# A change to a kernel

A Trainium2 kernel in raw Bass. Each change is traced through the code before it is run; then its result is given, and at the end why.

## The inputs

From the reference program:

~~~python
D_MODEL = 1024
BATCH = 1
SEQ = 1024
DEPTH = 1
GRID_W = 64
CTX_LEN = 256
EPS = 1e-6
DA_HEADS = 4
DA_D = 64
DA_DV = 2 * DA_D
ROPE_AXIS_DIM = DA_D // 2
ROPE_THETA = 10000.0
Q_BLOCK = 128
GDN_HEADS = 4
GDN_DK = 128
GDN_DV = 128
CONV_K = 3
CHUNK = 64
N_EXPERTS = 16
EXPERT_FF = 1024
CAP_FACTOR = 2
DA_QK = DA_HEADS * 2 * DA_D
DA_V = DA_HEADS * DA_DV
GDN_QK = GDN_HEADS * GDN_DK
GDN_V = GDN_HEADS * GDN_DV
GDN_QKV = 2 * GDN_QK + GDN_V
GDN_AB = 2 * 2 * GDN_HEADS
D_MIX = DA_V + GDN_V
IN_SPLIT_POINTS = (DA_QK, 2 * DA_QK, 2 * DA_QK + DA_V, 2 * DA_QK + DA_V + GDN_QKV, 2 * DA_QK + DA_V + GDN_QKV + GDN_V)
IN_COLS = 2 * DA_QK + DA_V + GDN_QKV + GDN_V + GDN_AB
SSM_WIDTH = D_MODEL // 2
SSM_GROUP = 16
SSM_GROUPS = SSM_WIDTH // SSM_GROUP
SSM_STATE = 64
N_HEADS = 8
HEAD_DIM = 64
ATTN_WIDTH = N_HEADS * HEAD_DIM
KV_DIM = HEAD_DIM
IDX_HEADS = 4
IDX_DIM = 64
INDEX_TOPK = 256
N_BRANCH = 2
D_FF = -(-8 * D_MODEL // (3 * 256)) * 256
RMS_EPS = 1e-6
DT_MIN = 1e-3
def setup_inputs(seed=0):
    out = dict(first_inputs(seed))
    for name, value in second_inputs(seed + 1).items():
        if name != "x":
            out[name + "_2"] = value
    return out
def setup_inputs(seed=0):
    import zlib
    import numpy as np
    out = dict(_drawn_inputs(seed))
    spreads = {}
    factors = {'b_mod': 3.756,
     'norm1_g': 3.579,
     'gdn_norm_g': 4.614,
     'lam_q1': 6.201,
     'lam_k1': 2.882,
     'lam_q2': 8.0,
     'lam_k2': 5.76,
     'da_subln_g': 4.333,
     'norm2_g': 4.183,
     'norm1_g_2': 5.786,
     'A_re_2': 64.0,
     'A_im_2': 33.184,
     'log_dt_2': 35.656,
     'B_re_2': 47.48,
     'B_im_2': 47.736,
     'C_re_2': 45.928,
     'C_im_2': 47.12,
     'b_glu_2': 48.995,
     'q_norm_g_2': 8.0,
     'k_norm_g_2': 8.0,
     'idx_k_norm_g_2': 8.0,
     'norm2_g_2': 3.576}
    for name, (base, spread) in spreads.items():
        noise = np.random.default_rng([zlib.crc32(name.encode()), seed]).standard_normal(out[name].shape)
        drawn = base * np.exp(spread * noise) if base else spread * noise
        out[name] = jnp.asarray(drawn.astype(out[name].dtype))
    for name, factor in factors.items():
        out[name] = (out[name] * factor).astype(out[name].dtype)
    return out
~~~

## The kernel

This version passes the check below. Parts that the changes do not touch are left out, as marked.

~~~python
from contextlib import ExitStack
import numpy as np
import concourse.bass as bass
from concourse import mybir
F32 = mybir.dt.float32
U32 = mybir.dt.uint32
I32 = mybir.dt.int32
I32 = mybir.dt.int32
ALU = mybir.AluOpType
ACT = mybir.ActivationFunctionType
AX = mybir.AxisListType.X
P = 128
D = 1024
KD = D // P
L = 1024
LC = 256
LA = LC + L
TC, TL, TA = LC // P, L // P, LA // P
# ... lines 19 to 23 left out
SG, SP, SN = 32, 16, 64
CH = 8
# ... lines 26 to 57 left out
class Arena:
    def __init__(self, tensor, words):
        self.tensor, self.words, self.used = tensor, words, {}
    def take(self, name, *shape, high=False):
        n = int(np.prod(shape))
        if high:
            at = self.words - n
            for a, b in sorted(self.used.values(), reverse=True):
                if b <= at:
                    break
                at = min(at, a - n)
        else:
            at = 0
            for a, b in sorted(self.used.values()):
                if at + n <= a:
                    break
                at = max(at, b)
        assert at >= 0 and at + n <= self.words, f"{name}: {at + n} of {self.words} words"
        assert name not in self.used, name
        self.used[name] = (at, at + n)
        v = self.tensor[:, at:at + n]
        if len(shape) > 1:
            axes = [f"a{i}" for i in range(len(shape))]
            v = v.rearrange(f"p ({' '.join(axes)}) -> p {' '.join(axes)}", **dict(zip(axes[:-1], shape)))
        return v
    def give(self, *names):
        for name in names:
            del self.used[name]
class Steps:
    def __init__(self, eng, sem, base=0):
        self.eng, self.sem, self.n = eng, sem, base
# ... lines 89 to 98 left out
def stage_entry(e):
    nc, A, ps = e.nc, e.arena, e.ps
# ... lines 101 to 108 left out
    junk, junk2 = A.take("junk", D), A.take("junk2", D)
    ss = A.take("ss", TA)
# ... lines 111 to 114 left out
    s_w, s_x = [e.sem(f"en_w{i}") for i in range(4)], [e.sem(f"en_x{i}") for i in range(TA)]
# ... lines 116 to 118 left out
    bank = lambda t, half: (5 + 2 * t + half) % 8
    s_w3 = e.sem("en_w3b")
    e.s_damm = e.keep_sem("dap_mm")
    with nc.Block() as block:
# ... lines 123 to 149 left out
        def _(pe):
            pe.wait_ge(s_silu, 1)
            def turned(t):
                pe.wait_ge(s_xn, t + 1)
                if t == 1:
                    pe.wait_ge(s_row, 1)
                elif t == 3:
                    pe.wait_ge(s_mod, 1)
                elif t >= 4:
                    pe.wait_ge(s_eva, t - 3)
                    pe.wait_ge(s_evd, t - 3)
                for k in range(KD):
                    last = nc.tensor.transpose(ps[:, bank(t, k // 4), (k % 4) * P:(k % 4 + 1) * P], xa[:, t, k * P:(k + 1) * P], e.ident)
                last.then_inc(s_tr, 1)
# ... lines 164 to 188 left out
        def _(act):
# ... lines 190 to 201 left out
            def root(t):
                act.wait_ge(s_rs, t + 1)
                nc.scalar.activation(ss[:, t:t + 1], ss[:, t:t + 1], ACT.Sqrt).then_inc(s_rt, 1)
# ... lines 205 to 259 left out
def stage_da_project(e):
    nc, A = e.nc, e.arena
# ... lines 262 to 284 left out
    first = {c: min(i for i, t in enumerate(tasks) if t[1] == c) for c in range(3)}
# ... lines 286 to 289 left out
    with nc.Block() as block:
# ... lines 291 to 311 left out
        def _(pe):
# ... lines 313 to 317 left out
            done = 0
# ... lines 319 to 401 left out
def stage_da(e):
    nc, A, ps = e.nc, e.arena, e.ps
# ... lines 404 to 408 left out
    o, ss, lamv, sub = e.o_da, e.ss_da, e.lamv, e.sub
# ... lines 410 to 425 left out
    with nc.Block() as block:
# ... lines 427 to 440 left out
        def _(pe):
# ... lines 442 to 453 left out
            def turn(i, g):
                if g == 0:
                    pe.wait_ge(s_comb, i + 1)
                    if i:
                        pe.wait_ge(s_aT, 2 * i)
                elif g == 1:
                    pe.wait_ge(s_aT0, i + 1)
                else:
                    pe.wait_ge(s_aT, 2 * i + 1)
                for j in GROUPS[g]:
                    ins = nc.tensor.transpose(ps[:, 6, (j % 4) * P:(j % 4 + 1) * P], pr[:, i % SLOTS, 0, j * P:(j + 1) * P], e.ident)
                ins.then_inc(s_tr, 1)
# ... lines 466 to 487 left out
        def _(act):
# ... lines 489 to 501 left out
            def squares(i):
                t, h = steps[i]
                act.wait_ge(s_o, i + 1)
                if i >= 2:
                    act.wait_ge(s_sq, i - 1)
                nc.scalar.activation(sq[:, i % 2], o[:, t, h * P:(h + 1) * P], ACT.Square, accum_out=ss[:, t, h:h + 1]).then_inc(s_sq, 1)
# ... lines 508 to 561 left out
def stage_gdn_project(e):
    nc, A = e.nc, e.arena
# ... lines 564 to 585 left out
    V = lambda b, sh: (xc[:, b, sh:sh + LC], xc[:, b, LC + 2 + sh:LC + 2 + sh + L])
# ... lines 587 to 591 left out
    o, ss, sub = e.o_da, e.ss_da, e.sub
# ... lines 593 to 600 left out
    first = lambda m, r: r == (0 if m >= GH else 1)
# ... lines 602 to 605 left out
    with nc.Block() as block:
# ... lines 607 to 627 left out
        def _(pe):
# ... lines 629 to 646 left out
            def logits(t):
                if t == 0:
                    pe.wait_ge(s_abw, 16)
                for k in range(KD):
                    ins = nc.tensor.matmul(e.ps[:, 4, 16 * t:16 * t + 16], e.hT[:, k, t * P:(t + 1) * P], wab[:, k], start=(k == 0), stop=(k == KD - 1))
                ins.then_inc(s_ab, 1)
# ... lines 653 to 657 left out
            def rows():
# ... lines 659 to 703 left out
        def _(act):
# ... lines 705 to 717 left out
            def root(i):
                n = ranges[norms[i][1]][1]
                act.wait_ge(s_ss, i + 1)
                if i >= NI:
                    act.wait_ge(s_nrm, i - NI + 1)
                nc.scalar.activation(inv[:, i % NI, 0:n], e.ps[:, 6 + i % 2, 0:n], ACT.Sqrt, bias=e.eps[:, 0:1]).then_inc(s_ln, 1)
# ... lines 724 to 845 left out
def stage_gdn(e):
    nc, A, ps = e.nc, e.arena, e.ps
    Y = A.take("f_Y", 2, TA, GH, P)
# ... lines 849 to 864 left out
    S = A.take("f_state", 2, 2, GH, P)
# ... lines 866 to 870 left out
    e.w_o = A.tensor[:, A.words - KD * D:A.words].rearrange("p (k n) -> p k n", n=D)
    e.s_wo = e.keep_sem("or_wo")
# ... lines 873 to 875 left out
    blk_d, inv_d, invt_d = (nc.dram_tensor(f"gd_{n}", (3, P, 1024), F32).ap() for n in ("blk", "inv", "invt"))
# ... lines 877 to 879 left out
    bank = lambda i: ps[:, i, :].rearrange("p (h n) -> p h n", h=GH)
# ... lines 881 to 892 left out
    turned, kt_tr = e.sem("gd_turned"), both("kttr")
# ... lines 894 to 906 left out
    with nc.Block() as block:
        @block.sync
        def _(sp):
# ... lines 910 to 948 left out
            def inverses_in(g):
                lo, hi = groups[g]
                sp.wait_ge(inv_st[g], 32)
                for d in range(2):
                    straight, turn = (inv_d, invt_d) if d == 0 else (invt_d, inv_d)
# ... lines 954 to 1175 left out
        def _(act):
# ... lines 1177 to 1203 left out
            def gate_out(g):
# ... lines 1205 to 1207 left out
                nc.scalar.activation(go[:, g % 2], ps[:, 6 + g % 2, :], ACT.Copy).then_inc(gate_ev, 1)
# ... lines 1209 to 1223 left out
            for s in range(TA):
# ... lines 1225 to 1228 left out
                for d in range(2):
                    act.wait_ge(u_mm[d], s + 1)
                    nc.scalar.activation(U[:, d], bank(d), ACT.Copy).then_inc(u_in[d], 1)
# ... lines 1232 to 1240 left out
                if lat and s in firsts[0]:
                    for d in range(2):
                        act.wait_ge(o_mm[d], s - TC + 1)
                        nc.scalar.activation(og(chunk[d][s] - TC), bank(2 + d), ACT.Copy).then_inc(o_ev[d], 1)
# ... lines 1245 to 1250 left out
        def _(dve):
            TT = nc.vector.tensor_tensor
            step, pst = Steps(dve, own), Steps(dve, pstep)
            def turn(g):
                lo, hi = groups[g]
                if g >= 1:
                    dve.wait_ge(blk_st[g - 1], 128)
                dve.wait_ge(nb, 2 * hi)
                for b in range(4):
                    ins = nc.vector.transpose(TB[q32(b), 0:GH * (hi - lo)].rearrange("p u c -> p (u c)"),
                                              Y[q32(b), 1, lo:hi, :, q32(b)].rearrange("p s h c -> p (s h) c"))
                ins.then_inc(turned, 1)
# ... lines 1263 to 1282 left out
            for n, (d, s, c) in enumerate(unit):
                dve.wait_ge(dec, n + 1)
                dve.wait_ge(kk_mm, n + 1)
                nc.vector.scalar_tensor_tensor(out=Y[:, d, s], in0=bank(4 + n % 2), scalar=-1.0, in1=GR[:, n % 4],
                                               op0=ALU.mult, op1=ALU.mult).then_inc(nb, 1)
                if (n + 1) % 8 == 0:
                    turn(n // 8)
# ... lines 1290 to 1294 left out
            turn(2)
# ... lines 1296 to 1306 left out
            for s in range(TA):
                lat = s >= TC
                for d in range(2):
                    c = chunk[d][s]
                    dve.wait_ge(r_mm[d], s + 1)
                    TT(KT[:, eg_slot(s, d)], e.gvt[:, c].rearrange("p (h n) -> p h n", h=GH), bank(d), ALU.subtract).then_inc(r_in[d], 1)
# ... lines 1313 to 1333 left out
    A.give("f_rows", "f_bk0", "f_bk1", "f_bt", "f_tb", "f_tmp", "f_ptmp", "f_xta", "f_xtb", "f_go", "f_eg", "f_kt", "f_kd", "f_u", "f_state", "f_gs", "f_p5", "f_p6",
           "g_small", "gqT", "gkT", "gvt")
def stage_gdn_out(e):
    nc, A = e.nc, e.arena
    e.catB = A.take("catB", GH, L)
    gate = A.take("gate", GH, L)
    gn = A.take("gdn_norm", 1)
    e.rows, e.g2 = A.take("rows", 4, D), A.take("norm2", D)
    e.w_r, e.s_wr = A.take("w_r", KD, NE), e.keep_sem("or_wr")
    A.take("w_o", KD, D, high=True)
    assert A.used["w_o"][1] == A.words
    e.s_rows2, e.s_g2 = e.keep_sem("go_rows"), e.keep_sem("go_g2")
    sq = A.take("gsq", 2, GH * GD)
    ss = A.take("gss", TL, GH)
    s_in, s_gate, s_sq, s_ss, s_rt, s_own, s_y, s_tr, s_silu, s_ev = (
        e.sem(f"go_{n}") for n in ("in", "gate", "sq", "ss", "rt", "own", "y", "tr", "silu", "ev"))
    h4 = lambda v: v.rearrange("p (h n) -> p h n", h=GH)
    with nc.Block() as block:
        @block.sync
        def _(sp):
            sp.dma_start(gate, e.gate_dram.rearrange("h p n -> p h n")).then_inc(s_gate, 16)
            with nc.allow_non_contiguous_dma("gain by channel"):
                sp.dma_start(gn, e.in_["gdn_norm_g"][0].rearrange("(p a) -> p a", a=1)).then_inc(s_in, 16)
            sp.dma_start(e.w_o[:, 4:], e.in_["w_out"][0].rearrange("(k p) n -> p k n", p=P)[:, 4:]).then_inc(e.s_wo, 16)
            for i in range(2):
                sp.wait_ge(e.s_rowst[i], 64)
            sp.dma_start(e.rows, e.rows_dram.partition_broadcast(P)).then_inc(e.s_rows2, 16)
            sp.dma_start(e.g2, broadcast_rows(e.in_["norm2_g"][0])).then_inc(e.s_g2, 16)
            sp.dma_start(e.w_r, e.in_["w_router"][0].rearrange("(k p) n -> p k n", p=P)).then_inc(e.s_wr, 16)
        @block.scalar
        def _(act):
# ... lines 1365 to 1371 left out
            for h in range(GH):
                nc.scalar.activation(gate[:, h], gate[:, h], ACT.Silu).then_inc(s_silu, 1)
        @block.vector
        def _(dve):
# ... lines 1376 to 1386 left out
            def gated(t):
                dve.wait_ge(s_tr, t + 1)
                tok = slice(t * P, (t + 1) * P)
                nc.vector.scalar_tensor_tensor(out=e.catB[:, :, tok], in0=h4(e.ps[:, 4 + t % 4, :]), scalar=gn[:, 0:1], in1=gate[:, :, tok],
# ... lines 1391 to 1399 left out
        def _(pe):
            def turn(t):
                pe.wait_ge(s_y, t + 1)
                if t >= 4:
                    pe.wait_ge(s_ev, t - 3)
                for h in range(GH):
                    ins = nc.tensor.transpose(e.ps[:, 4 + t % 4, h * P:(h + 1) * P], e.og(t)[:, h * P:(h + 1) * P], e.ident)
                ins.then_inc(s_tr, 1)
            def first_half(t, j):
                for k in range(4):
                    nc.tensor.matmul(e.ps[:, 2 * t + j, :], e.catA[:, k, t * P:(t + 1) * P], e.w_o[:, k, j * 512:(j + 1) * 512], start=(k == 0), stop=(k == 3))
            pe.wait_ge(e.s_wo, 16)
# ... lines 1412 to 1414 left out
            turn(0)
            turn(1)
            first_half(1, 1)
            for t in range(2, TL):
                turn(t)
    A.give("gate", "gdn_norm", "gsq", "gss", "f_Y")
def stage_out_router(e):
    nc, A, ps = e.nc, e.arena, e.ps
    e.affT = A.take("affT", L // 2, high=True)
    x1 = A.take("x1", TL, D)
    w = e.w_o
    xr = A.take("x_ring", 2, D)
    wr, s_w = e.w_r, e.s_wr
    h2 = A.take("h2", 2, D)
    h2T = A.take("h2T", 2, KD, P)
    junk = A.take("junk", D)
# ... lines 1431 to 1442 stand in the diff
        @block.sync
        def _(sp):
            for t in range(TL):
                if t >= 2:
                    sp.wait_ge(s_x1, 2 * (t - 1))
                sp.dma_start(xr[:, t % 2], e.in_["x"][0, t * P:(t + 1) * P, :]).then_inc(s_x[t % 2], 16)
        @block.gpsimd
        def _(pool):
            pool.wait_ge(e.s_rows2, 16)
            pool.wait_ge(e.s_g2, 16)
            nc.gpsimd.tensor_tensor(e.rows[:, 2], e.rows[:, 2], e.g2, ALU.mult).then_inc(s_gain, 1)
            for t in range(TL + 1):
                if t < TL:
                    pool.wait_ge(s_x1, 2 * (t + 1))
                    pool.dma_start(e.x_dram[t * P:(t + 1) * P, :], x1[:, t]).then_inc(s_xst, 16)
                if t:
                    pool.wait_ge(s_h2, t)
                    pool.dma_start(e.h_dram[(t - 1) * P:t * P, :], h2[:, (t - 1) % 2]).then_inc(s_hst[(t - 1) % 2], 16)
# ... lines 1461 to 1464 left out
        def _(pe):
            def turn(t):
                pe.wait_ge(s_h2, t + 1)
                if t:
                    pe.wait_ge(s_hT, t)
                for k in range(KD):
                    ins = nc.tensor.transpose(ps[:, 4 + k // 4, (k % 4) * P:(k % 4 + 1) * P], h2[:, t % 2, k * P:(k + 1) * P], e.ident)
                ins.then_inc(s_tr, 1)
            def logits(t):
                pe.wait_ge(s_hT, t + 1)
                if t == 0:
                    pe.wait_ge(s_w, 16)
# ... lines 1477 to 1495 stand in the diff
            for q in range(4):
                ins = nc.tensor.transpose(ps[0:2 * NE, 7, q * P:(q + 1) * P], pr[:, 2 * q:2 * q + 2].rearrange("p a n -> p (a n)"), e.ident)
            ins.then_inc(s_at, 1)
        @block.scalar
        def _(act):
            def squares(t):
                act.wait_ge(s_x1, 2 * (t + 1))
                if t:
                    act.wait_ge(s_sq, t)
                nc.scalar.activation(junk, x1[:, t], ACT.Square, accum_out=ss[:, t:t + 1]).then_inc(s_sq, 1)
            def root(t):
                act.wait_ge(s_var, t + 1)
                nc.scalar.activation(ss[:, t:t + 1], ss[:, t:t + 1], ACT.Sqrt).then_inc(s_rt, 1)
            def turned(t):
                act.wait_ge(s_tr, t + 1)
# ... lines 1511 to 1521 stand in the diff
        @block.vector
        def _(dve):
            step = Steps(dve, s_own)
            def residual(t):
                if t == 0:
                    dve.wait_ge(e.s_rows2, 16)
                for j in range(2):
                    c = slice(512 * j, 512 * j + 512)
                    dve.wait_ge(s_mm, 2 * t + j + 1)
                    nc.vector.tensor_tensor(x1[:, t, c], ps[:, 2 * (t % 2) + j, :], e.rows[:, 0, c], ALU.mult).then_inc(s_x1a, 1)
                    dve.wait_ge(s_x1a, 2 * t + j + 1)
                    if j == 0:
                        dve.wait_ge(s_x[t % 2], 16 * (t // 2 + 1))
                    nc.vector.tensor_tensor(x1[:, t, c], x1[:, t, c], xr[:, t % 2, c], ALU.add).then_inc(s_x1, 1)
            def spread(t):
                v = ss[:, t:t + 1]
                dve.wait_ge(s_sq, t + 1)
                step(nc.vector.tensor_scalar(v, v, 1.0 / D, EPS, ALU.mult, ALU.add))
                nc.vector.reciprocal(v, v).then_inc(s_var, 1)
            def modulated(t):
                b = t % 2
                dve.wait_ge(s_rt, t + 1)
                if t == 0:
                    dve.wait_ge(s_gain, 1)
                if t >= 2:
                    dve.wait_ge(s_hst[b], 16 * (t // 2))
# ... lines 1548 to 1557 stand in the diff
            step(nc.vector.tensor_reduce(sm[:, 0], lg, AX, ALU.max))
            nc.vector.tensor_tensor(pr, lg, all_(sm[:, 0]), ALU.subtract).then_inc(s_mx, 1)
            dve.wait_ge(s_ex, 1)
            step(nc.vector.tensor_reduce(sm[:, 1], pr, AX, ALU.add))
            step(nc.vector.reciprocal(sm[:, 2], sm[:, 1]))
# ... lines 1563 to 1569 stand in the diff
    e.gateT, e.idxT = A.take("gateT", NE), A.take("idxT", NE)
    H = 2 * NE
    names = ("gate", "up", "down")
    e.W = {n: A.take("w_" + n, 2, 4, FF) for n in names}
    val = A.take("val", CAP)
    idx = A.take("idx", CAP)
    idf = A.take("idxf", CAP)
    back = A.take("back", 2, CAP)
    both = A.take("both", 4, NE)
    s_max, s_idx, s_rep, s_f, s_tr, s_own = (e.sem(f"ch_{n}") for n in ("max", "idx", "rep", "f", "tr", "own"))
    idx_u = idx.bitcast(U32)
    e.s_we = {n: [e.keep_sem(f"ex_{n}{i}") for i in range(2)] for n in names}
    with nc.Block() as block:
# ... lines 1583 to 1589 left out
        def _(dve):
            step = Steps(dve, s_own)
            a = e.affT[0:H, :]
            for r in range(CAP // 8):
                s8 = slice(8 * r, 8 * r + 8)
# ... lines 1595 to 1610 left out
            step(nc.vector.tensor_tensor(d, low_i, i0, ALU.subtract))
# ... lines 1612 to 1623 left out
    A.give("val", "idx", "idxf", "back", "both", "affT")
def stage_experts(e):
    nc, A, ps = e.nc, e.arena, e.ps
    names = ("gate", "up", "down")
    W, s_w = e.W, e.s_we
    TG, TU = (A.take(f"w_sums_{n}", 3, 4, 512, high=True) for n in ("gate", "up"))
    xe = A.take("xe", D)
    xT = A.take("xT", 2, KD, P)
    SA = A.take("x_sums", 3, 4, 64)
    C = A.take("products", 3, 512)
    um = A.take("up_moved", 512)
    y = A.take("y", D)
    hT = A.take("hidT", KD, P)
    hid = e.rows[:, 0]
    e.x_out = A.tensor[:, A.words - TL * D:A.words].rearrange("p (t n) -> p t n", n=D)
# ... lines 1639 to 1642 left out
    s_k1, s_k5, s_u1, s_u2, s_c22, s_c12, s_c21 = (e.sem(f"ex_{n}") for n in ("k1", "k5", "u1", "u2", "c22", "c12", "c21"))
# ... lines 1644 to 1647 left out
    T = {"gate": TG, "up": TU}
    c12, c21, c22 = C[:, 0], C[:, 1], C[:, 2]
    lo, hi = slice(0, 64), slice(64, 128)
    a11, a12, a21, a22 = (lambda i, k0=k0, r=r: xT[:, i % 2, k0:k0 + 4, r] for k0, r in ((0, lo), (4, lo), (0, hi), (4, hi)))
    S1, S2, S4 = (SA[:, j] for j in range(3))
    X, Y, Z, V = range(4)
    src = {n: e.in_["w_" + n][0].rearrange("e (p k) n -> e p k n", k=KD) for n in names}
    J, AR, AI, DT = SG // 2, 0, 1, 2
    e.s_small = e.keep_sem("st_in")
    g = lambda n: e.in_[n + "_2"][0]
    with nc.Block() as block:
        @block.sync
        def _(sp):
# ... lines 1661 to 1672 left out
            sp.dma_start(e.rows[:, 1], broadcast_rows(e.in_["final_g"])).then_inc(s_fgain, 16)
            sp.dma_start(e.rows[:, 2], broadcast_rows(e.in_["norm1_g_2"][0])).then_inc(s_fgain, 16)
            def load(n, i, half):
                sp.dma_start(W[n][:, half], src[n][i, :, 4 * half:4 * half + 4, :]).then_inc(s_w[n][half], 16)
            for i in range(NE):
# ... lines 1678 to 1680 left out
                if i + 1 < NE:
                    sp.wait_ge(s_t3, 2 * i + 2)
                    sp.wait_ge(s_p, 7 * i + 1)
                    load("gate", i + 1, 0)
# ... lines 1685 to 1688 left out
                if i + 1 < NE:
                    sp.wait_ge(s_t4, 2 * i + 2)
                    sp.wait_ge(s_p, 7 * i + 6)
                    load("gate", i + 1, 1)
# ... lines 1693 to 1697 left out
        def _(pool):
# ... lines 1699 to 1711 left out
            nc.gpsimd.tensor_tensor(e.rows[:, 2], e.rows[:, 2], e.rows[:, 1], ALU.mult).then_inc(e.s_gains, 1)
            pool.wait_ge(e.s_gains, 1)
            nc.gpsimd.tensor_tensor(e.rows[:, 1], e.rows[:, 1], e.rows[:, 1], ALU.mult).then_inc(e.s_gains, 1)
# ... lines 1715 to 1721 left out
        def _(pe):
            def pair(bank, left, right, first, last):
                for k in range(4):
                    nc.tensor.matmul(ps[lo, bank, :], left[:, k], right["gate"][:, k], start=first and k == 0, stop=last and k == 3, skip_group_check=not first)
                    ins = nc.tensor.matmul(ps[hi, bank, :], left[:, k], right["up"][:, k], start=first and k == 0, stop=last and k == 3, skip_group_check=not first)
# ... lines 1727 to 1731 left out
            def turn(rows, signal):
                for k in range(KD):
                    ins = nc.tensor.transpose(ps[:, 6 + k // 4, (k % 4) * P:(k % 4 + 1) * P], rows.rearrange("p (m k) -> p k m", k=KD)[:, k], e.ident)
                ins.then_inc(signal, 1)
# ... lines 1736 to 1753 left out
            for i in range(NE):
# ... lines 1755 to 1764 left out
                if i:
                    pe.wait_ge(s_c12, i)
# ... lines 1767 to 1774 left out
                if i:
                    pe.wait_ge(s_c21, i)
# ... lines 1777 to 1788 left out
                pe.wait_ge(s_u2, i + 1)
# ... lines 1790 to 1793 left out
        def _(act):
            def rows_in(i):
# ... lines 1796 to 1798 left out
                nc.scalar.activation(xT[:, i % 2], ps[:, 6:8, :].rearrange("p a (b c) -> p (a b) c", c=P), ACT.Copy).then_inc(s_xT, 1)
            def opened(out, gate, up, signal):
                nc.scalar.activation(out, gate, ACT.Silu)
                nc.scalar.activation(um[lo], up, ACT.Copy).then_inc(signal, 1)
            rows_in(0)
            for i in range(NE):
                if i:
                    act.wait_ge(s_c21, i)
                    nc.scalar.activation(hid[hi, 0:512], c21[lo], ACT.Silu).then_inc(s_g21, 1)
# ... lines 1808 to 1810 left out
                nc.scalar.activation(c12, ps[:, X, :], ACT.Copy).then_inc(s_k1, 1)
                if i:
# ... lines 1813 to 1815 left out
                    nc.scalar.activation(hT, ps[:, 6:8, :].rearrange("p a (b c) -> p (a b) c", c=P), ACT.Copy).then_inc(s_hT, 1)
# ... lines 1817 to 1819 left out
                nc.scalar.activation(c22, ps[:, Z, :], ACT.Copy).then_inc(s_k5, 1)
# ... lines 1821 to 1824 left out
                act.wait_ge(s_c22, i + 1)
                nc.scalar.activation(hid[hi, 512:], c22[lo], ACT.Silu).then_inc(s_g22, 1)
                act.wait_ge(s_c12, i + 1)
                act.wait_ge(s_m11, i + 1)
                opened(hid[lo, 512:], c12[lo], c12[hi], s_g12)
            act.wait_ge(s_c21, NE)
            nc.scalar.activation(hid[hi, 0:512], c21[lo], ACT.Silu).then_inc(s_g21, 1)
            act.wait_ge(s_ht, NE)
            act.wait_ge(s_d, 2 * (NE - 1))
            nc.scalar.activation(hT, ps[:, 6:8, :].rearrange("p a (b c) -> p (a b) c", c=P), ACT.Copy).then_inc(s_hT, 1)
        @block.vector
        def _(dve):
            TT = nc.vector.tensor_tensor
            def first_sums(i, of):
                for n in of:
# ... lines 1840 to 1842 left out
                    TT(T[n][:, 0], B[n]["12"], B[n]["11"], ALU.subtract).then_inc(s_t1, 1)
            def token_sums(i):
# ... lines 1845 to 1847 left out
                TT(S1, a21(i), a22(i), ALU.add).then_inc(s_sa, 1)
                dve.wait_ge(s_sa, 4 * i + 1)
                TT(S2, S1, a11(i), ALU.subtract).then_inc(s_sa, 1)
                dve.wait_ge(s_sa, 4 * i + 2)
                TT(S4, a12(i), S2, ALU.subtract).then_inc(s_sa, 1)
                TT(a21(i), a11(i), a21(i), ALU.subtract).then_inc(s_sa, 1)
            def last_corner(i):
                dve.wait_ge(s_p, 7 * i + 7)
                TT(c21, c21, ps[:, V, :], ALU.add).then_inc(s_c21, 1)
                dve.wait_ge(s_g21, i + 1)
                TT(hid[hi, 0:512], hid[hi, 0:512], c21[hi], ALU.mult).then_inc(s_m21, 1)
# ... lines 1859 to 1866 left out
            for i in range(NE):
                if i:
                    last_corner(i - 1)
                for n in names[0:2]:
                    dve.wait_ge(s_w[n][1], 16 * (i + 1))
                    dve.wait_ge(s_t1, 2 * i + 2)
                    TT(T[n][:, 1], B[n]["22"], T[n][:, 0], ALU.subtract).then_inc(s_t2, 1)
                dve.wait_ge(s_p, 7 * i + 2)
                dve.wait_ge(s_t2, 2 * i + 2)
                for n in names[0:2]:
                    TT(T[n][:, 0], B[n]["22"], B[n]["12"], ALU.subtract).then_inc(s_t3, 1)
                if i:
                    output(i - 1)
                for j, n in enumerate(names[0:2]):
                    dve.wait_ge(s_t2, 2 * i + j + 1)
                    TT(T[n][:, 2], B[n]["21"], T[n][:, 1], ALU.subtract).then_inc(s_t4, 1)
                dve.wait_ge(s_p, 7 * i + 4)
                dve.wait_ge(s_k1, i + 1)
                TT(c12, c12, ps[:, Y, :], ALU.add).then_inc(s_u1, 1)
                dve.wait_ge(s_u1, i + 1)
                TT(c21, c12, ps[:, V, :], ALU.add).then_inc(s_u2, 1)
# ... lines 1888 to 1909 left out
def stage_between(e):
    nc, A, ps = e.nc, e.arena, e.ps
    e.w_p2, e.s_wp2 = A.take("w_p2", 3, KD, 512, high=True), [e.keep_sem(f"p2_w{i}") for i in range(3)]
    e.hT2 = A.take("hT2", KD, L)
    x, s_x = e.x_out, e.s_xout
    x2 = A.take("x2", 4, D)
    xn = A.take("xn", 3, D)
    junk = A.take("junk", 2, D)
    ss = A.take("ss", 2, TL)
# ... lines 1919 to 1926 left out
    with nc.Block() as block:
# ... lines 1928 to 1953 left out
        def _(act):
            def squares(t):
                act.wait_ge(s_x[t], 16)
                if t >= 4:
                    act.wait_ge(s_s1, t - 3)
                nc.scalar.activation(x2[:, t % 4], x[:, t], ACT.Square, scale=D ** -0.5, accum_out=ss[:, 0, t:t + 1]).then_inc(s_sq, 1)
            def turned(t):
                for j in range(2):
                    act.wait_ge(s_tr, 2 * t + j + 1)
                    nc.scalar.activation(e.hT2[:, 4 * j:4 * j + 4, t * P:(t + 1) * P],
                                         ps[:, (2 * t + j) % 8, :].rearrange("p (a b) -> p a b", b=P), ACT.Copy).then_inc(s_ev, 1)
# ... lines 1965 to 2005 left out
def stage_project2(e):
    nc, A, ps = e.nc, e.arena, e.ps
# ... lines 2008 to 2015 left out
    J = SG // 2
# ... lines 2017 to 2022 left out
    V = A.take("V", 2 * J, CH, SP, high=True)
# ... lines 2024 to 2034 left out
    ss = A.take("ss", TL, G)
# ... lines 2036 to 2048 left out
    (AR, AI, DT, T1, MAG, MAG8, TH, KK, R, SN_, CS, R2, ABR, ABI, DEN, NR_, CR, CI, X1, X2, P2R, P2I, P4R, P4I, P8R, P8I, FR, FI, G1, G2) = range(30)
    c_ = lambda i: q[:, i]
    with nc.Block() as block:
# ... lines 2052 to 2129 left out
        def _(act):
# ... lines 2131 to 2140 left out
            def squares(t):
                if t >= 2:
                    act.wait_ge(s_ss, t - 1)
                act.wait_ge(s_ev, TL + t + 1)
                nc.scalar.activation(sq[:, t % 2], r[:, t, 0:G * HD], ACT.Square).then_inc(s_sq, 1)
# ... lines 2146 to 2316 left out
        ins = nc.vector.tensor_scalar(junk[j][:, 0:b.shape[-1]], b, cand.bitcast(F32)[:, j:j + 1], 0.0, ALU.is_ge, ALU.add, accum_out=count[:, j:j + 1])
# ... lines 2318 to 2329 left out
        step(nc.vector.scalar_tensor_tensor(out=cand, in0=cand, scalar=1 << (n - 1), in1=drop, op0=ALU.bitwise_xor, op1=ALU.bitwise_xor))
# ... lines 2331 to 2342 left out
        step(nc.vector.scalar_tensor_tensor(out=equal[:, 0:w], in0=rank[:, 0:w], scalar=room[:, j:j + 1], in1=equal[:, 0:w], op0=ALU.is_le, op1=ALU.mult))
        step(nc.vector.scalar_tensor_tensor(out=b, in0=b, scalar=t, in1=equal[:, 0:w], op0=ALU.is_gt, op1=ALU.add))
def stage_ssm(e):
    nc, A, ps = e.nc, e.arena, e.ps
    J = SG // 2
# ... lines 2348 to 2360 left out
    Y = A.take("Y", CH, 512)
# ... lines 2362 to 2383 left out
    with nc.Block() as block:
# ... lines 2385 to 2423 left out
        def _(pe):
# ... lines 2425 to 2441 left out
            def gate(c):
# ... lines 2443 to 2546 left out
        def _(dve):
# ... lines 2548 to 2563 left out
            for b in range(4):
# ... lines 2565 to 2583 left out
                T = t1.rearrange("p (j c) -> p j c", j=4)
# ... lines 2585 to 2600 left out
    nc, A, ps = e.nc, e.arena, e.ps
# ... lines 2602 to 2712 left out
def stage_sparse(e):
    nc, A, ps = e.nc, e.arena, e.ps
# ... lines 2715 to 2737 left out
    with nc.Block() as block:
# ... lines 2739 to 2754 left out
        def _(pe):
            def logits(k):
                a, i, d = duos[k]
                if k:
                    pe.wait_ge(s_pm, 2 * k)
                for c in range(0, (i + 1) * P, 512):
                    w = min(512, (i + 1) * P - c)
                    for m in range(2):
                        hh = slice(64 * m, 64 * m + 64)
                        ins = nc.tensor.matmul(ps[:, 2 * m + c // 512, 0:w], e.hd[hh, d, i * P:(i + 1) * P], e.hd[hh, KB, c:c + w], start=True, stop=True)
                ins.then_inc(s_lg, 1)
# ... lines 2766 to 2775 left out
            def turn(k, m):
                a, i, d = duos[k]
                pe.wait_ge(s_nm, 2 * k + m + 1)
                if 2 * k + m:
                    pe.wait_ge(s_pT, 2 * k + m)
                for b in range(i + 1):
                    ins = nc.tensor.transpose(ps[:, 4 + b // 4, (b % 4) * P:(b % 4 + 1) * P], pr[:, k % 2, m, b * P:(b + 1) * P], e.ident)
                ins.then_inc(s_tr, 1)
# ... lines 2784 to 2806 left out
        def _(act):
# ... lines 2808 to 2813 left out
            def turned(k, m):
                a, i, d = duos[k]
                act.wait_ge(s_tr, 2 * k + m + 1)
                if k:
                    act.wait_ge(s_pv, k)
                nc.scalar.activation(pT[:, m, 0:i + 1], ps[:, 4:6, :].rearrange("p a (b c) -> p (a b) c", c=P)[:, 0:i + 1], ACT.Copy).then_inc(s_pT, 1)
# ... lines 2820 to 2906 left out
def stage_merge(e):
    nc, A, ps = e.nc, e.arena, e.ps
# ... lines 2909 to 2911 left out
    S, T, T4 = A.take("w_sums", 4, 2, 512), A.take("y_sums", 3, 2, 512), A.take("y_sum4", 2, 512)
# ... lines 2913 to 2920 left out
    bank = lambda q, i: ps[:, 4 * (q % 2) + i, :]
    group = lambda u: 5 * (u // 4) + 1 + u % 4
    s_first, s_copied, s_c11, s_z11, s_mm, s_fifth, s_sum, s_t, s_u, s_c21, s_c22, s_free, s_done, s_pool, s_own, s_pown = (
        e.sem(f"mg_{n}") for n in ("first", "copied", "c11", "z11", "mm", "fifth", "sum", "t", "u", "c21", "c22", "free", "done", "pool", "own", "pown"))
# ... lines 2925 to 2928 left out
    with nc.Block() as block:
# ... lines 2930 to 2945 left out
        def _(pe):
            def product(out, w, y, m, start, stop, join=False):
                for k in range(2):
                    ins = nc.tensor.matmul(out, w[:, k, m * P:(m + 1) * P], y[:, k], start=start and k == 0, stop=stop and k == 1, skip_group_check=join)
                return ins
# ... lines 2951 to 3116 left out
def stage_out2(e):
    nc, A, ps = e.nc, e.arena, e.ps
# ... lines 3119 to 3123 left out
    xr = A.take("x_ring", 2, D)
    g = A.take("gain", 2, D)
    h = A.take("h", 2, D)
    junk = A.take("junk", D)
    ss = A.take("ss", TL)
    s_x = [e.sem(f"o2_xin{i}") for i in range(2)]
# ... lines 3130 to 3132 left out
    with nc.Block() as block:
# ... lines 3134 to 3151 left out
        def _(pe):
            def turn(t):
                pe.wait_ge(s_h, t + 1)
                if t >= 2:
                    pe.wait_ge(s_ev, 2 * (t - 1))
                for k in range(KD):
                    ins = nc.tensor.transpose(ps[:, 4 + 2 * (t % 2) + k // 4, (k % 4) * P:(k % 4 + 1) * P], h[:, t % 2, k * P:(k + 1) * P], e.ident)
                    if k % 4 == 3:
                        ins.then_inc(s_tr, 1)
# ... lines 3161 to 3175 left out
        def _(act):
            def squares(t):
                act.wait_ge(s_x4, t + 1)
                if t:
                    act.wait_ge(s_sq, t)
                nc.scalar.activation(junk, e.x4[:, t], ACT.Square, accum_out=ss[:, t:t + 1]).then_inc(s_sq, 1)
            def root(t):
                act.wait_ge(s_var, t + 1)
                nc.scalar.activation(ss[:, t:t + 1], ss[:, t:t + 1], ACT.Sqrt).then_inc(s_rt, 1)
            def turned(t):
                for j in range(2):
                    act.wait_ge(s_tr, 2 * t + j + 1)
                    nc.scalar.activation(e.hT3[:, 4 * j:4 * j + 4, t * P:(t + 1) * P], ps[:, 4 + 2 * (t % 2) + j, :].rearrange("p (a b) -> p a b", b=P), ACT.Copy).then_inc(s_ev, 1)
# ... lines 3189 to 3196 left out
        def _(dve):
            step = Steps(dve, s_own)
            def residual(t):
                dve.wait_ge(s_x[t % 2], 16 * (t // 2 + 1))
                nc.vector.scalar_tensor_tensor(out=e.x4[:, t], in0=xr[:, t % 2], scalar=e.r3[:, t:t + 1], in1=g[:, 0], op0=ALU.mult, op1=ALU.mult).then_inc(s_x3, 1)
                dve.wait_ge(s_x3, t + 1)
                dve.wait_ge(s_mm, t + 1)
                nc.vector.tensor_tensor(two(e.x4[:, t]), two(e.x4[:, t]), ps[:, 2 * (t % 2):2 * (t % 2) + 2, :], ALU.add).then_inc(s_x4, 1)
            def spread(t):
                v = ss[:, t:t + 1]
                dve.wait_ge(s_sq, t + 1)
                step(nc.vector.tensor_scalar(v, v, 1.0 / D, EPS, ALU.mult, ALU.add))
                nc.vector.reciprocal(v, v).then_inc(s_var, 1)
            def modulated(t):
                dve.wait_ge(s_rt, t + 1)
                if t == 0:
                    dve.wait_ge(s_g[1], 16)
                if t >= 2:
                    dve.wait_ge(s_tr, 2 * (t - 1))
                nc.vector.scalar_tensor_tensor(out=h[:, t % 2], in0=e.x4[:, t], scalar=ss[:, t:t + 1], in1=g[:, 1], op0=ALU.mult, op1=ALU.mult).then_inc(s_h, 1)
# ... lines 3217 to 3222 left out
def stage_ffn_up(e):
    nc, A, ps = e.nc, e.arena, e.ps
# ... lines 3225 to 3232 left out
    s_mm, s_ws, s_hs, s_ev, s_u, s_c, s_sg, s_h = (e.sem(f"fu_{n}") for n in ("mm", "ws", "hs", "ev", "u", "c", "sg", "h"))
    src = [e.in_[n][0].rearrange("(k p) n -> p k n", p=P) for n in ("w_ffn_gate_2", "w_ffn_up_2")]
    half = lambda k0, n0: e.hT3[:, k0:k0 + 4, n0:n0 + 512]
    B11, B12, B21, B22 = half(0, 0), half(0, 512), half(4, 0), half(4, 512)
    room = e.x4.rearrange("p a (b n) -> p (a b) n", n=512)
    T1, T2, T4 = (room[:, 4 * i:4 * i + 4] for i in range(3))
    T3 = B12
    tt = [room[:, 12:16], products]
    a11, a12, a21, a22 = (lambda q, i=i, k0=k0: w[:, q % 3, k0:k0 + 4, i * P:(i + 1) * P] for i, k0 in ((0, 0), (0, 4), (1, 0), (1, 4)))
    s1, s2, s4 = (lambda q, i=i: WS[:, q % 2, i] for i in range(3))
    X, Y, Z, W = (lambda q, i=i: ps[:, 4 * (q % 2) + i, :] for i in range(4))
    with nc.Block() as block:
# ... lines 3245 to 3263 left out
        def _(pe):
            def product(q, out, left, right, first, last, sums=None):
                for k in range(4):
                    if sums is not None and q == 0:
                        pe.wait_ge(s_hs, sums + 2 * k)
                    ins = nc.tensor.matmul(out(q), left[:, k], right[:, k], start=first and k == 0, stop=last and k == 3, skip_group_check=not first)
                ins.then_inc(s_mm, 1)
# ... lines 3271 to 3359 left out
def stage_ffn_down(e):
    nc, A, ps = e.nc, e.arena, e.ps
    KC = DFF // P // 2
# ... lines 3363 to 3366 left out
    B11 = lambda c: e.w_down0[:, c] if c < 2 else b11[:, c - 2]
    B12, B21, B22 = (lambda c, b=b: b[:, c] for b in (b12, b21, b22))
    A11, A12, A21, A22 = (lambda c, i=i, k=k: e.hid[:, k * KC + c, 512 * i:512 * i + 512] for i, k in ((0, 0), (0, 1), (1, 0), (1, 1)))
    T1 = T2 = T4 = B12
    T3 = B11
    S1 = S4 = A21
    S2 = S3 = A11
    N1, N5, N6, N3, N7, N2, N4 = range(7)
# ... lines 3375 to 3381 left out
    s_p1, s_p5, s_u2, s_out = (e.sem(f"fd_{n}") for n in ("p1", "p5", "u2", "out"))
# ... lines 3383 to 3386 left out
    X, Z = 0, 4
    with nc.Block() as block:
# ... lines 3389 to 3453 left out
        def _(dve):
            TT = nc.vector.tensor_tensor
            product = lambda n: dve.wait_ge(s_mm, KC * n + KC)
# ... lines 3457 to 3519 left out
        tensor = ctx.enter_context(nc.sbuf_tensor("arena", [P, words], F32))
        e.ps = ctx.enter_context(nc.psum_tensor("psum", [P, 8, 512], F32))
        e.arena = Arena(tensor, words)
# ... lines 3523 to 3530 left out
        e.catA = e.arena.take("catA", 4, L)
# ... lines 3532 to 3558 left out
~~~

## The check

Each version is built for the chip and then run in the instruction-level simulator with its race detector on. The run must end, and the outputs must be finite and agree with the reference within bounds. A version can fail by a data race, a semaphore race, a deadlock, NaN or inf, wrong values, a read of memory that it has not written, or a refusal by the build. The simulator fills memory that was never written with NaN and refuses most reads of bytes that still belong to an earlier tile.

## Change 1, to the kernel above

~~~diff
--- before.py
+++ after.py
@@ -1431,12 +1431,25 @@
     ss = A.take("ss", TL)
     sm = A.take("r_small", 3, TL)
     pr = A.take("r_probs", TL, NE)
+    T1, T2, T3, T4 = (A.take(f"w_sum{n}", 4, 512) for n in (1, 2, 3, 4))
+    first, fifth = A.take("first", 512), A.take("fifth", 512)
     e.x_dram = nc.dram_tensor("x_scratch", (L, D), F32).ap()
     e.h_dram = nc.dram_tensor("h_scratch", (L, D), F32).ap()
     s_x, s_hst = [e.sem(f"or_xin{i}") for i in range(2)], [e.keep_sem(f"or_hst{i}") for i in range(2)]
     s_mm, s_x1, s_x1a, s_sq, s_var, s_rt, s_own, s_h2, s_tr, s_hT, s_lg, s_mx, s_ex, s_pr, s_at, s_gain = (
         e.sem(f"or_{n}") for n in ("mm", "x1", "x1a", "sq", "var", "rt", "own", "h2", "tr", "hT", "lg", "mx", "ex", "pr", "at", "gain"))
     s_xst = e.keep_sem("or_xst")
+    s_ws, s_pr, s_ls, s_first, s_fifth, s_c11, s_u2, s_c12, s_u3, s_c22, s_c21 = (
+        e.sem(f"or_{n}") for n in ("wsum", "blk", "lsum", "first", "fifth", "c11", "u2", "c12", "u3", "c22", "c21"))
+    lo, hi = slice(0, 512), slice(512, D)
+    B11, B12, B21, B22 = w[:, 0:4, lo], w[:, 0:4, hi], w[:, 4:8, lo], w[:, 4:8, hi]
+    a11, a12, a21, a22 = (lambda u, c=c, i=i: c[:, :, (2 * u + i) * P:(2 * u + i + 1) * P] for c, i in ((e.catA, 0), (e.catB, 0), (e.catA, 1), (e.catB, 1)))
+    S1 = S4 = a21
+    S2 = S3 = a11
+    N1, N5, N6, N2, N3, N7, N4 = range(7)
+    X, Z, Y, V = range(4)
+    NU = TL // 2
+    done = lambda u, n: 7 * (u - 1) + n + 1
     slot = lambda t: 2 * (t % 4) + t // 4
     cat = lambda k: e.catA[:, k] if k < 4 else e.catB[:, k - 4]
     with nc.Block() as block:
@@ -1477,19 +1490,57 @@
                 for k in range(KD):
                     ins = nc.tensor.matmul(ps[:, 6, slot(t) * NE:(slot(t) + 1) * NE], h2T[:, t % 2, k], wr[:, k], start=(k == 0), stop=(k == KD - 1))
                 ins.then_inc(s_lg, 1)
+            def product(bank, l, r, start):
+                for k in range(4):
+                    ins = nc.tensor.matmul(ps[:, bank, :], l[:, k], r[:, k], start=start and k == 0, stop=k == 3, skip_group_check=not start)
+                ins.then_inc(s_pr, 1)
             pe.wait_ge(e.s_wo, 32)
-            for t in range(TL):
+            for t in range(2):
                 for j in range(2):
-                    if t >= 2:
-                        pe.wait_ge(s_x1a, 2 * (t - 2) + j + 1)
-                    for k in range(0 if t >= 2 else 4, KD):
-                        if t and j == 1 and k == 4:
-                            turn(t - 1)
-                        ins = nc.tensor.matmul(ps[:, 2 * (t % 2) + j, :], cat(k)[:, t * P:(t + 1) * P], w[:, k, j * 512:(j + 1) * 512],
-                                               start=(k == 0), stop=(k == KD - 1), skip_group_check=t < 2)
+                    for k in range(4, KD):
+                        ins = nc.tensor.matmul(ps[:, 2 * t + j, :], cat(k)[:, t * P:(t + 1) * P], w[:, k, j * 512:(j + 1) * 512], start=False, stop=(k == KD - 1), skip_group_check=True)
                     ins.then_inc(s_mm, 1)
-                if t:
-                    logits(t - 1)
+            for u in range(1, NU):
+                if u == 1:
+                    pe.wait_ge(s_x1a, 1)
+                else:
+                    pe.wait_ge(s_c11, u - 1)
+                product(X, a11(u), B11, True)
+                if u == 1:
+                    pe.wait_ge(s_x1a, 2)
+                else:
+                    pe.wait_ge(s_c12, u - 1)
+                pe.wait_ge(s_ls, 4 * (u - 1) + 1)
+                pe.wait_ge(s_ws, 1)
+                product(Z, S1(u), T1, True)
+                turn(2 * u - 2)
+                if u == 1:
+                    pe.wait_ge(s_x1a, 3)
+                else:
+                    pe.wait_ge(s_u3, u - 1)
+                pe.wait_ge(s_ls, 4 * (u - 1) + 2)
+                pe.wait_ge(s_ws, 2)
+                product(Y, S2(u), T2, True)
+                turn(2 * u - 1)
+                logits(2 * u - 2)
+                pe.wait_ge(s_first, u)
+                product(X, a12(u), B21, False)
+                logits(2 * u - 1)
+                pe.wait_ge(s_fifth, u)
+                pe.wait_ge(s_ls, 4 * (u - 1) + 3)
+                product(Z, S4(u), B22, False)
+                pe.wait_ge(s_u2, u)
+                pe.wait_ge(s_ls, 4 * (u - 1) + 4)
+                pe.wait_ge(s_ws, 3)
+                product(Y, S3(u), T3, False)
+                if u == 1:
+                    pe.wait_ge(s_x1a, 4)
+                else:
+                    pe.wait_ge(s_c21, u - 1)
+                pe.wait_ge(s_ws, 4)
+                product(V, a22(u), T4, True)
+            turn(TL - 2)
+            logits(TL - 2)
             turn(TL - 1)
             logits(TL - 1)
             pe.wait_ge(s_pr, 1)
@@ -1511,11 +1562,29 @@
                 if t >= 2:
                     act.wait_ge(s_lg, t - 1)
                 nc.scalar.activation(h2T[:, t % 2], ps[:, 4:6, :].rearrange("p a (b c) -> p (a b) c", c=P), ACT.Copy).then_inc(s_hT, 1)
-            for t in range(TL):
-                if t:
-                    turned(t - 1)
-                squares(t)
-                root(t)
+            squares(0)
+            root(0)
+            squares(1)
+            root(1)
+            for u in range(1, NU):
+                act.wait_ge(s_pr, done(u, N1))
+                if u > 1:
+                    act.wait_ge(s_u3, u - 1)
+                nc.scalar.activation(first, ps[:, X, :], ACT.Copy).then_inc(s_first, 1)
+                if u > 1:
+                    squares(2 * u - 1)
+                    root(2 * u - 1)
+                act.wait_ge(s_pr, done(u, N5))
+                if u > 1:
+                    act.wait_ge(s_c22, u - 1)
+                nc.scalar.activation(fifth, ps[:, Z, :], ACT.Copy).then_inc(s_fifth, 1)
+                turned(2 * u - 2)
+                turned(2 * u - 1)
+                squares(2 * u)
+                root(2 * u)
+            squares(TL - 1)
+            root(TL - 1)
+            turned(TL - 2)
             turned(TL - 1)
             act.wait_ge(s_mx, 1)
             nc.scalar.activation(pr, pr, ACT.Exp).then_inc(s_ex, 1)
@@ -1548,10 +1617,69 @@
                     dve.wait_ge(s_tr, t - 1)
                 step(nc.vector.scalar_tensor_tensor(out=h2[:, b], in0=x1[:, t], scalar=ss[:, t:t + 1], in1=e.rows[:, 2], op0=ALU.mult, op1=ALU.mult))
                 nc.vector.tensor_tensor(h2[:, b], h2[:, b], e.rows[:, 1], ALU.add).then_inc(s_h2, 1)
-            for t in range(TL):
-                residual(t)
-                spread(t)
-                modulated(t)
+            TT = nc.vector.tensor_tensor
+            gate = e.rows[:, 0]
+            def first_sum(u):
+                TT(S1(u), a21(u), a22(u), ALU.add).then_inc(s_ls, 1)
+            dve.wait_ge(e.s_wo, 32)
+            TT(T1, B12, B11, ALU.subtract).then_inc(s_ws, 1)
+            dve.wait_ge(s_ws, 1)
+            TT(T2, B22, T1, ALU.subtract).then_inc(s_ws, 1)
+            residual(0)
+            TT(T3, B22, B12, ALU.subtract).then_inc(s_ws, 1)
+            spread(0)
+            modulated(0)
+            first_sum(1)
+            residual(1)
+            for u in range(1, NU):
+                ta, tb = 2 * u, 2 * u + 1
+                va, vb = x1[:, ta], x1[:, tb]
+                dve.wait_ge(s_pr, done(u, N1))
+                dve.wait_ge(s_ls, 4 * (u - 1) + 1)
+                TT(S2(u), S1(u), a11(u), ALU.subtract).then_inc(s_ls, 1)
+                spread(ta - 1)
+                modulated(ta - 1)
+                dve.wait_ge(s_pr, done(u, N5))
+                dve.wait_ge(s_ls, 4 * (u - 1) + 2)
+                TT(S4(u), a12(u), S2(u), ALU.subtract).then_inc(s_ls, 1)
+                if u == 1:
+                    dve.wait_ge(s_ws, 2)
+                    TT(T4, B21, T2, ALU.subtract).then_inc(s_ws, 1)
+                dve.wait_ge(s_pr, done(u, N6))
+                dve.wait_ge(s_ls, 4 * (u - 1) + 3)
+                TT(S3(u), a22(u), S2(u), ALU.subtract).then_inc(s_ls, 1)
+                dve.wait_ge(s_first, u)
+                TT(va[:, hi], first, ps[:, Y, :], ALU.add).then_inc(s_u2, 1)
+                dve.wait_ge(s_pr, done(u, N2))
+                TT(va[:, lo], ps[:, X, :], gate[:, lo], ALU.mult).then_inc(s_c11, 1)
+                if u + 1 < NU:
+                    first_sum(u + 1)
+                dve.wait_ge(s_pr, done(u, N3))
+                dve.wait_ge(s_u2, u)
+                TT(va[:, hi], va[:, hi], ps[:, Z, :], ALU.add).then_inc(s_c12, 1)
+                dve.wait_ge(s_c12, u)
+                step(TT(va[:, hi], va[:, hi], gate[:, hi], ALU.mult))
+                dve.wait_ge(s_c11, u)
+                dve.wait_ge(s_x[0], 16 * (u + 1))
+                TT(va, va, xr[:, 0], ALU.add).then_inc(s_x1, 2)
+                dve.wait_ge(s_pr, done(u, N7))
+                TT(vb[:, lo], first, ps[:, Y, :], ALU.add).then_inc(s_u3, 1)
+                dve.wait_ge(s_u3, u)
+                dve.wait_ge(s_fifth, u)
+                TT(vb[:, hi], vb[:, lo], fifth, ALU.add).then_inc(s_c22, 1)
+                dve.wait_ge(s_c22, u)
+                step(TT(vb[:, hi], vb[:, hi], gate[:, hi], ALU.mult))
+                dve.wait_ge(s_x[1], 16 * (u + 1))
+                TT(vb[:, hi], vb[:, hi], xr[:, 1, hi], ALU.add).then_inc(s_x1, 1)
+                spread(ta)
+                dve.wait_ge(s_pr, done(u, N4))
+                TT(vb[:, lo], vb[:, lo], ps[:, V, :], ALU.add).then_inc(s_c21, 1)
+                dve.wait_ge(s_c21, u)
+                step(TT(vb[:, lo], vb[:, lo], gate[:, lo], ALU.mult))
+                TT(vb[:, lo], vb[:, lo], xr[:, 1, lo], ALU.add).then_inc(s_x1, 1)
+                modulated(ta)
+            spread(TL - 1)
+            modulated(TL - 1)
             all_ = lambda v: v.unsqueeze(2).broadcast_to([P, TL, NE])
             lg = ps[:, 6, 0:TL * NE].rearrange("p (t n) -> p t n", n=NE)
             dve.wait_ge(s_lg, TL)
@@ -1563,7 +1691,7 @@
             nc.vector.tensor_tensor(pr, pr, all_(sm[:, 2]), ALU.mult).then_inc(s_pr, 1)
             dve.wait_ge(s_at, 1)
             nc.vector.tensor_copy(e.affT[0:2 * NE, :], ps[0:2 * NE, 7, :]).then_inc(s_own, 1)
-    A.give("x1", "w_o", "x_ring", "w_r", "h2", "h2T", "junk", "ss", "r_small", "r_probs", "catA", "catB", "norm2")
+    A.give("x1", "w_o", "x_ring", "w_r", "h2", "h2T", "junk", "ss", "r_small", "r_probs", "w_sum1", "w_sum2", "w_sum3", "w_sum4", "first", "fifth", "catA", "catB", "norm2")
 def stage_choose(e):
     nc, A, ps = e.nc, e.arena, e.ps
     e.q_small, e.Bn, e.Cn = A.take("q_small", 40, SG // 2), A.take("Bn", 2, SG // 2, SP), A.take("Cn", 2, 4, P)
~~~

### Trace

1. The diff, hunk by hunk.
   - Setup: adds T1..T4 (4x512 words each), `first` and `fifth`; semaphores ws, blk, lsum, first, fifth, c11, u2, c12, u3, c22, c21; views B11..B22 of w_o and a11..a22 of catA/catB; banks X=0, Z=1, Y=2, V=3. The second unpacking rebinds `s_pr`.
   - PE: tiles 0 and 1 stay plain. For u=1..3, seven products per pair of tiles, each adding 1 to `s_pr`.
   - ACT: copies bank X to `first` and Z to `fifth`; `squares`, `root` and `turned` are reordered.
   - DVE: forms T1..T4 and S1..S4 (in place in catA), and combines the banks into x1 tiles 2u and 2u+1.
   - Give: releases the six new arena names.

2. Algebra. S1=a21+a22, S2=S1-a11, S4=a12-S2, and S3=a22-S2=a11-a21. T1=B12-B11, T2=B22-T1, T3=B22-B12, T4=B21-T2. X gives a11·B11+a12·B21=C11. Y holds N6, then N6+N7. Z holds N5, then N5+N3. C12=first+N6+Z. C22=first+Y+fifth, with Y by then N6+N7. C21=first+Y+N4, where T4 has its sign flipped, so adding is right. The formulas hold.

3. In-place operands. S1(u) overwrites a21(u) before any product needs raw a21; for u=1 that is catA columns 384..511, which tiles 0 and 1 do not use. S2 overwrites a11 after `dve.wait_ge(s_pr, done(u, N1))`. S4 overwrites S1 after N5, and S3 overwrites S2 after N6. N3 waits for `s_ls` 4(u-1)+3 and N7 for 4(u-1)+4. With u=2, done(2,N1)=8, done(2,N5)=9, done(2,N6)=10 match the PE issue order N1,N5,N6,N2,N3,N7,N4. Last trip: done(3,N4)=21. These close.

4. Could a bank be overwritten while it is read? For u=1, X, Z, Y, V wait for `s_x1a` 1, 2, 3, 4, which residual(0) and residual(1) raise in that bank order. For u=2, X waits for `s_c11` 1 (DVE has read X, and N2 already followed the `first` copy through `s_first`). Z waits for `s_c12` 1; N3 waited for `s_fifth`, so the ACT read of Z is behind it too. Y waits for `s_u3` 1 and V for `s_c21` 1. Within a pair, N7 into Y waits for `s_u2`. The joining products use start=False on the same whole bank, so the has_written bits left by N1, N5 and N6 make them accumulate. No collision here.

5. `first` and `fifth` reuse. ACT waits for `s_u3` u-1 before rewriting `first`; both reads, into va and vb, are ahead of that in the chain (u2 gates N7, which gates u3). `fifth` waits for `s_c22` u-1. Both are closed.

6. `s_x1` counts. Tiles 0 and 1 give 4; each pair gives 2, then 1, then 1: 6, 7, 8 for u=1. The sync queue's tile 4 load waits for 6, after slot 0 was read; tile 5 waits for 8, after both halves of slot 1 were read. squares(2) waits for 6 and squares(3) for 8. `s_x[0]` 16(u+1) is tile 2u's load. Consistent.

7. Is there a cycle? Trip u=1: PE runs N1, N5, then turn(0) needs `s_h2` 1, given by modulated(0) before the loop. turn(1) needs `s_h2` 2 and `s_hT` 1: DVE does modulated(1) after S2, and ACT does turned(0) after `fifth`. logits(1) needs turned(1), next on ACT. ACT squares(2) needs `s_x1` 6, which needs N3; N3 needs `s_fifth`, already raised. DVE spread(2) then finds `s_sq` 3. Trip u=2: ACT copies `first`, then squares(3) finds 8, and DVE spread(3) gets `s_sq` 4. Trip u=3 repeats this with tiles 4 and 5; after it ACT does squares(7), and turn(6) needs modulated(6), which DVE issues in trip 3. No cycle.

8. Same-engine read after write on DVE. T2 waits for `s_ws` 1, T4 for 2; S2, S4 and S3 wait for `s_ls`; va and vb chains wait for u2, c12, c11, u3, c22, c21, or go through `step`. The body of Steps is left out, but the residual and spread code relies on it in the same form. PE waits for `s_ws` 1, 2, 3, 4 before T1..T4. Closed.

9. The name `s_pr`. The first unpacking, kept, binds it to `or_pr`; the added line `s_ws, s_pr, s_ls, ...` binds it to `or_blk`. Which uses see the new one? All closures and blocks come later, so every use does. Uses: `ins.then_inc(s_pr, 1)` in `product`; the DVE waits and ACT waits on done(u, n); and two unchanged lines of the softmax tail: `nc.vector.tensor_tensor(pr, pr, all_(sm[:, 2]), ALU.mult).then_inc(s_pr, 1)` and, on PE, `pe.wait_ge(s_pr, 1)`.

10. Tail by hand. After u=3, the products have raised `s_pr` to 21. PE does turn(6), logits(6), turn(7), logits(7), then `pe.wait_ge(s_pr, 1)`. The value has been at least 1 since N1 of u=1, so the wait passes at once. PE then issues `nc.tensor.transpose(ps[0:2 * NE, 7, ...], pr[:, 2 * q:2 * q + 2]...)`. DVE meanwhile waits for `s_lg` TL=8, raised by the very logits(7) just before it. Only then does it reduce the maxima and write `pr` by the subtract; ACT writes it by Exp after `s_mx`; DVE writes it once more by the multiply, raising `s_pr` to 22. Nothing between these three writes and the PE reads orders them: no other PE wait stands before the transposes.

11. Does `s_at` or some other edge rescue this? `s_at` goes from PE to DVE after the transposes and guards only the copy of bank 7. The writes of `pr` come before that wait, so they remain concurrent with the reads. The Trainium skill's overview page says engines run in parallel and synchronise only through semaphores, so the order is missing on every schedule.

12. Would the fault be a semaphore race instead? DVE's increment to 22 comes after its own wait for 21, so increments by PE and DVE are ordered, and every done(u, n) wait is met by PE's counts. The tail wait is met by a legitimate, ordered, wrong increment. The conflict is therefore on the bytes of `pr`. Whether those bytes also still hold NaN depends on earlier arena use, which is left out; in that case the NaN would show as a consequence of the same race.

13. Space. New words are 8192+1024=9216 per partition, 36 KiB. The arena total and the preceding holdings are partly left out, so no sum can be formed.

14. Weighing. The block multiplication is consistent in algebra, banks, counts and order. The certain fault is the rebound `s_pr`: PE reads `pr` unordered with the DVE and ACT writes. The forecast is a data race on `pr` in the router's final transposes; stale or NaN affinities are the secondary symptom.

Verdict before the run: it fails with a data race (chance of passing: 4 in 100).

### Result

The version failed with a data race.

~~~text
RaceCondition: Single-core race (core 0)
WRITE(arena) without proper synchronization with prior op READ(arena) which is PE instruction #3134, but this WRITE is only synchronized with PE instructions through #3133.
Prior Instruction I-8246 :  PE Matmult wait:S[or_blk]>=1 out=[dt.float32@psum_set+3584:[[4096, 32], [1, 128]]] in=[dt.float32@arena_set:[[53100, 128], [1, 128]], dt.float32@arena_set+29762:[[53100, 128], [1, 32]]] start_tensor_calc=True stop_tensor_calc=True is_transpose=True tile_size=(128, 32) tile_position=(0, 0) 
Current Instruction I-8556 : DVE TensorTensor wait:S[or_own]>=26 out=[dt.float32@arena_set+29762:[[53100, 128], [1, 128]]] in=[dt.float32@psum_set+3072:[[4096, 128], [1, 128]], dt.float32@arena_set+29738:[[53100, 128], [1, 8], [0, 16]]] op=AluOpType.subtract  update:S[or_mx]++1
~~~

## Trying a fix

Steps 9 and 10 found this: I-8246, the PE transpose into bank 7 (3584), waits for `or_blk` at 1, while I-8556, the DVE subtract, writes `pr` at 29762. The tail needs its own semaphore; renaming `or_pr` takes three lines, fewer than renaming the product count.

~~~diff
--- before.py
+++ after.py
@@ -1437,5 +1437,5 @@
     e.h_dram = nc.dram_tensor("h_scratch", (L, D), F32).ap()
     s_x, s_hst = [e.sem(f"or_xin{i}") for i in range(2)], [e.keep_sem(f"or_hst{i}") for i in range(2)]
-    s_mm, s_x1, s_x1a, s_sq, s_var, s_rt, s_own, s_h2, s_tr, s_hT, s_lg, s_mx, s_ex, s_pr, s_at, s_gain = (
+    s_mm, s_x1, s_x1a, s_sq, s_var, s_rt, s_own, s_h2, s_tr, s_hT, s_lg, s_mx, s_ex, s_norm, s_at, s_gain = (
         e.sem(f"or_{n}") for n in ("mm", "x1", "x1a", "sq", "var", "rt", "own", "h2", "tr", "hT", "lg", "mx", "ex", "pr", "at", "gain"))
     s_xst = e.keep_sem("or_xst")
@@ -1544,5 +1544,5 @@
             turn(TL - 1)
             logits(TL - 1)
-            pe.wait_ge(s_pr, 1)
+            pe.wait_ge(s_norm, 1)
             for q in range(4):
                 ins = nc.tensor.transpose(ps[0:2 * NE, 7, q * P:(q + 1) * P], pr[:, 2 * q:2 * q + 2].rearrange("p a n -> p (a n)"), e.ident)
@@ -1689,5 +1689,5 @@
             step(nc.vector.tensor_reduce(sm[:, 1], pr, AX, ALU.add))
             step(nc.vector.reciprocal(sm[:, 2], sm[:, 1]))
-            nc.vector.tensor_tensor(pr, pr, all_(sm[:, 2]), ALU.mult).then_inc(s_pr, 1)
+            nc.vector.tensor_tensor(pr, pr, all_(sm[:, 2]), ALU.mult).then_inc(s_norm, 1)
             dve.wait_ge(s_at, 1)
             nc.vector.tensor_copy(e.affT[0:2 * NE, :], ps[0:2 * NE, 7, :]).then_inc(s_own, 1)
~~~

`s_norm` is raised once, by the final multiply, which follows the subtract and the Exp; the PE transposes now wait for it. `s_pr` keeps exactly 21 product increments, and no `done` wait asks for more. No semaphore or arena word is added, and the DVE does not depend on the transposes before that multiply, so no cycle forms. The remaining risk is rounding from the block products moving a router choice, or a fault in a later stage that the race hid. Chance of passing: 88 in 100.

The patched version passed the check.

The run confirms the cause: with `s_norm` as the only gate on the transposes, the check passes, though the patched version was not run on a chip. It cures the fault, since the transposes follow the last write of `pr`, and it gives up nothing of the block multiplication. Another place to mend is the added unpacking `s_ws, s_pr, s_ls, ...`, with its uses in `product` and the `done` waits.

## Why change 1 failed

Two rules decide the case. In Python a name holds its last binding when the later closures and blocks read it, as the code does here. The Trainium skill's overview page states that engines synchronise only through semaphores. Before the change only the final multiply raised the tail's semaphore, which protected the transposes. A chip would be harmed: PE would transpose `pr` before the softmax is finished (not run).

The trace in hindsight. The forecast before the run was right, and steps 9, 10 and 12 decided it. One remark in step 8 is false: it says that the residual code relies on Steps in the same form. The printed `residual` never calls `step`; it orders its two operations with `dve.wait_ge(s_x1a, 2 * t + j + 1)`, and it is `spread` and `modulated` that use `step`. The forecast did not rest on this. The counts 21 and 22, the `s_x1` values 6 and 8, and the 9216 words recount.

Step 8 rested on the left-out body of Steps, and step 13 left the space sum open. The patched version settles both for the simulator, along with the bank, ordering and deadlock questions of steps 3 to 7. Its outputs also stayed within bounds, so the rounding risk named before the try did not show. Whether `pr` would also have held NaN stays open, because the failing run stopped at the race. No second fault showed.

To carry over. When a change adds a tuple of semaphores to a function that already has one, compare every new name with the existing ones, then check each unchanged wait on a repeated name against the new increments.
